# A change to a kernel

A Trainium2 kernel in Tile for eight cores. Each change is traced through the code before it is run; then its result is given, and at the end why.

## The inputs

From the reference program:

~~~python
D_MODEL = 1024
BATCH = 1
SEQ = 512
DEPTH = 1
DEC_BATCH = 1
DEC_SEQ = 512
PAST_LEN = 128
GRID_W = 64
QBLK = 128
D_PLE = 256
EPS = 1e-6
H_A = 4
DH_A = 64
W_A = H_A * 2 * DH_A
H_B = 8
KV_B = 2
REP_B = H_B // KV_B
DH_B = 64
W_B = H_B * DH_B
ROPE_THETA = 10000.0
H_C = 8
DH_C = 64
W_C = H_C * DH_C
NA_ROWS = 8
NA_COLS = 16
T5_BUCKETS = 32
T5_MAX_DIST = 128
IN_SIZES = (
    2 * H_A * DH_A, 2 * H_A * DH_A, W_A, W_A,
    W_B, KV_B * DH_B, KV_B * DH_B, W_B,
    W_C, W_C, W_C, W_C,
    3 * D_MODEL,
)
IN_W = sum(IN_SIZES)
kernel_name = "hybrid_diff_gqa_natten_encoder"
_drawn_inputs = setup_float32
def setup_float32(seed: int = 0) -> dict:
    key = jax.random.key(0)
    ks = jax.random.split(key, 20)
    f32 = jnp.float32
    def nrm(k, shape, scale):
        return jax.random.normal(k, shape, f32) * scale
    return {
        "x_prompt": nrm(ks[0], (BATCH, SEQ, D_MODEL), 1.0),
        "x_sample": nrm(ks[1], (DEC_BATCH, DEC_SEQ, D_MODEL), 1.0),
        "p_prompt": nrm(ks[2], (DEPTH, BATCH, SEQ, D_PLE), 1.0),
        "p_sample": nrm(ks[3], (DEPTH, DEC_BATCH, DEC_SEQ, D_PLE), 1.0),
        "t5_table": nrm(ks[4], (T5_BUCKETS, 2 * H_A), 0.2),
        "pre_norm_g": 1.0 + nrm(ks[5], (DEPTH, D_MODEL), 0.1),
        "w_in": nrm(ks[6], (DEPTH, D_MODEL, IN_W), D_MODEL ** -0.5),
        "lambda_qk": nrm(ks[7], (DEPTH, 4, DH_A), 0.1),
        "subln_g": 1.0 + nrm(ks[8], (DEPTH, 2 * DH_A), 0.1),
        "q_norm_g": 1.0 + nrm(ks[9], (DEPTH, DH_B), 0.1),
        "k_norm_g": 1.0 + nrm(ks[10], (DEPTH, DH_B), 0.1),
        "na_rpb": nrm(ks[11], (DEPTH, H_C, 2 * NA_ROWS - 1, 2 * NA_COLS - 1), 0.2),
        "w_branch_a": nrm(ks[12], (DEPTH, W_A, D_MODEL), W_A ** -0.5),
        "w_branch_b": nrm(ks[13], (DEPTH, W_B, D_MODEL), W_B ** -0.5),
        "w_branch_c": nrm(ks[14], (DEPTH, W_C, D_MODEL), W_C ** -0.5),
        "w_out": nrm(ks[15], (DEPTH, D_MODEL, D_MODEL), D_MODEL ** -0.5),
        "post_norm_g": 1.0 + nrm(ks[16], (DEPTH, D_MODEL), 0.1),
        "w_ple_proj": nrm(ks[17], (DEPTH, D_PLE, D_MODEL), D_PLE ** -0.5),
        "w_ple_gate": nrm(ks[18], (DEPTH, D_MODEL, D_MODEL), D_MODEL ** -0.5),
    }
def setup_float32(seed=0):
    import zlib
    import numpy as np
    out = dict(_drawn_inputs(seed))
    spreads = {}
    factors = {'q_norm_g': 8.0, 'k_norm_g': 8.0, 'na_rpb': 3.795}
    for name, (base, spread) in spreads.items():
        noise = np.random.default_rng([zlib.crc32(name.encode()), seed]).standard_normal(out[name].shape)
        drawn = base * np.exp(spread * noise) if base else spread * noise
        out[name] = __import__('jax').numpy.asarray(drawn.astype(out[name].dtype))
    for name, factor in factors.items():
        out[name] = (out[name] * factor).astype(out[name].dtype)
    return out
def setup_inputs():
    return {k: jnp.asarray(v).astype(jnp.bfloat16) for k, v in setup_float32(0).items()}
~~~

## The kernel

This version passes the check below.

~~~python
import math
import numpy as np
import concourse.bass as bass
from concourse import mybir
BF = mybir.dt.bfloat16
F32 = mybir.dt.float32
ACTF = mybir.ActivationFunctionType
ALU = mybir.AluOpType
AX = mybir.AxisListType
GROUPS = [list(range(8))]
EPS = 1e-6
NEG = -1e30
def input_shard_spec():
    return {}
def _t5_onehot():
    rel = np.arange(-511, 512)
    nb, max_exact = 16, 8
    ret = np.where(rel > 0, nb, 0)
    n = np.abs(rel)
    nf = np.maximum(n, 1).astype(np.float32)
    large = max_exact + (
        np.log(nf / np.float32(max_exact)) / np.float32(math.log(128 / max_exact)) * np.float32(nb - max_exact)
    ).astype(np.int32)
    large = np.minimum(large, nb - 1)
    bucket = ret + np.where(n < max_exact, n, large)
    oh = np.zeros((32, 1024), np.float32)
    oh[bucket, np.arange(1023)] = 1.0
    return oh
def _rope():
    t = np.arange(512)
    row, col = (t // 64).astype(np.float32), (t % 64).astype(np.float32)
    inv = np.float32(10000.0) ** (-np.arange(16, dtype=np.float32) / np.float32(16))
    ang = np.stack([row[:, None] * inv, col[:, None] * inv], axis=1)
    ang = np.stack([ang, ang], axis=2)
    cos, sin = np.cos(ang), np.sin(ang).copy()
    sin[:, :, 0, :] *= -1.0
    return cos.reshape(512, 64), sin.reshape(512, 64)
def _np_bf16(a):
    return np.asarray(a).astype(mybir.dt.np(BF))
def kernel(tc, ins, outs):
    nc = tc.nc
    xp, xs = ins["x_prompt"], ins["x_sample"]
    w_in = ins["w_in"]
    pid = nc.partition_id()
    s = pid % 2
    j = pid // 2
    kvg = pid // 4
    ident_d = nc.inline_tensor(_np_bf16(np.eye(128)), name="c_ident")
    oh_d = nc.inline_tensor(_np_bf16(_t5_onehot()), name="c_onehot")
    cos, sin = _rope()
    rope_np = np.stack([cos, sin], axis=1).reshape(4, 128, 2, 64).transpose(1, 2, 0, 3)
    rope_d = nc.inline_tensor(np.ascontiguousarray(rope_np.astype(np.float32)), name="c_rope")
    qc = np.arange(64)
    sc = np.clip(qc - 8, 0, 48)
    ok = (qc[None, :] >= sc[:, None]) & (qc[None, :] < sc[:, None] + 16)
    cm = np.where(ok, 0.0, NEG)[::-1]
    cmask_d = nc.inline_tensor(_np_bf16(np.concatenate([cm, cm], 0)), name="c_cmask")
    scr_a = nc.dram_tensor("scr_a", [2, 1024], BF)
    scr_c = nc.dram_tensor("scr_c", [2, 576], BF)
    zpad_d = nc.inline_tensor(_np_bf16(np.zeros((2, 48))), name="c_zpad")
    zpad2_d = nc.inline_tensor(_np_bf16(np.zeros((2, 63))), name="c_zpad2")
    with (
        tc.sbuf_pool(name="cst", bufs=1) as cp,
        tc.sbuf_pool(name="wrk", bufs=2) as wk,
        tc.psum_pool(name="ps", bufs=2) as ps,
    ):
        with tc.manual_schedule(engines={mybir.EngineType.SP, mybir.EngineType.Pool}):
            ident = cp.tile([128, 128], BF, name="ident")
            nc.sync.dma_start(out=ident[:], in_=ident_d[:, :])
            xt = cp.tile([128, 4, 1024], BF, name="xt", tag="s0")
            for rb in range(4):
                nc.sync.dma_start(out=xt[:, rb, :], in_=xp[0, rb * 128:(rb + 1) * 128, :], cond=(s == 0))
                nc.sync.dma_start(out=xt[:, rb, :], in_=xs[0, rb * 128:(rb + 1) * 128, :], cond=(s != 0))
            t5t = cp.tile([32, 2], BF, name="t5t")
            oh = cp.tile([32, 1024], BF, name="oh", tag="thg")
            preg = cp.tile([128, 8], BF, name="preg")
            gq = cp.tile([128, 4, 64], BF, name="gq")
            with nc.allow_non_contiguous_dma(reason="small"):
                nc.gpsimd.dma_start(out=t5t[:], in_=ins["t5_table"][:, bass.ds(j * 2, 2)])
                nc.gpsimd.dma_start(out=oh[:], in_=oh_d[:, :])
                nc.sync.dma_start(out=preg[:], in_=ins["pre_norm_g"][0, :].rearrange("(k p) -> p k", p=128))
            nc.gpsimd.dma_start(
                out=scr_c[:, 48:513],
                in_=ins["na_rpb"][0, bass.ds(j * 2, 2), :, :].rearrange("h a b -> h (a b)"),
            )
            nc.gpsimd.dma_start(out=scr_c[:, 0:48], in_=zpad_d[:, :])
            nc.gpsimd.dma_start(out=scr_c[:, 513:576], in_=zpad2_d[:, :])
            def wslice(col, n):
                return w_in[0, :, bass.ds(col, n)].rearrange("(k p) n -> p k n", p=128)
            tcols = [j * 128, 512 + j * 128, 3328 + j * 128, 3840 + j * 128, 1536 + j * 128, 2816 + j * 128, 4864 + j * 128]
            wTall = cp.tile([128, 8, 8, 128], BF, name="wTall", tag="s1")
            wT = [wTall[:, i] for i in range(7)]
            wV = cp.tile([128, 8, 512], BF, name="wV", tag="s2")
            def ldT(i):
                nc.sync.dma_start(out=wT[i], in_=wslice(tcols[i], 128))
            nc.sync.dma_start(out=wV[:, :, 64:128], in_=wslice(2560 + kvg * 64, 64))
            nc.sync.dma_start(out=wV[:, :, 0:64], in_=wslice(2688 + kvg * 64, 64))
            nc.sync.dma_start(out=wV[:, :, 128:256], in_=wslice(2048 + j * 128, 128))
            fb = cp.tile([128, 2, 16, 64], BF, name="fb")
            for a in range(2):
                nc.gpsimd.memset(fb[:, :, 15 * a:15 * a + 1, :], 0.0)
                for h in range(2):
                    nc.gpsimd.dma_start(
                        out=fb[a * 64:(a + 1) * 64, h, a:a + 15, :],
                        in_=bass.AP(scr_c, h * 576, [[1, 64], [31, 15], [1, 64]]),
                    )
            rope = cp.tile([128, 2, 4, 64], F32, name="rope", tag="mT")
            nc.gpsimd.dma_start(out=rope[:], in_=rope_d[:, :, :, :])
            for i, nm in enumerate(["q_norm_g", "k_norm_g"]):
                nc.gpsimd.dma_start(out=gq[:, 2 * i, :], in_=ins[nm][0, :].partition_broadcast(128))
            cmask = cp.tile([128, 64], BF, name="cmask")
            nc.gpsimd.dma_start(out=cmask[:], in_=cmask_d[:, :])
            lam_in = cp.tile([128, 4, 64], BF, name="lam_in")
            nc.gpsimd.dma_start(out=lam_in[:], in_=ins["lambda_qk"][0, :, :].partition_broadcast(128))
            sgc = cp.tile([128, 1], BF, name="sgc")
            with nc.allow_non_contiguous_dma(reason="small"):
                nc.gpsimd.dma_start(out=sgc[:], in_=ins["subln_g"][0, :].unsqueeze(1))
            ldT(0)
            ldT(1)
            relp = [ps.tile([2, 512], F32, name="pj", bufs=2) for _ in range(2)]
            relb = cp.tile([2, 1024], BF, name="relb", tag="mtile")
            for c in range(2):
                nc.tensor.matmul(relp[c][:], lhsT=t5t[:], rhs=oh[:, c * 512:(c + 1) * 512], start=True, stop=True)
                nc.vector.tensor_copy(out=relb[:, c * 512:(c + 1) * 512], in_=relp[c][:])
            nc.sync.dma_start(out=scr_a[:, :], in_=relb[:])
            tz = cp.tile([128, 2, 896], BF, name="tz")
            nc.sync.dma_start(out=tz[:], in_=bass.AP(scr_a, 0, [[1, 128], [1024, 2], [1, 896]]))
            nc.sync.dma_start(out=wV[:, :, 256:384], in_=wslice(1024 + j * 128, 128))
            nc.sync.dma_start(out=wV[:, :, 384:512], in_=wslice(4352 + j * 128, 128))
            for i in (4, 5, 2, 3, 6):
                ldT(i)
            xo = cp.tile([128, 1024], BF, name="xo")
            po = cp.tile([128, 256], BF, name="po")
            for h, (xx, pp) in enumerate([(xp, ins["p_prompt"]), (xs, ins["p_sample"])]):
                nc.sync.dma_start(out=xo[h * 64:(h + 1) * 64, :], in_=xx[0, bass.ds(pid * 64, 64), :])
                nc.sync.dma_start(out=po[h * 64:(h + 1) * 64, :], in_=pp[0, 0, bass.ds(pid * 64, 64), :])
            wg = [cp.tile([128, 8, 512], BF, name=f"wg{c}", tag="s0" if c == 0 else f"wg{c}") for c in range(6)]
            wb = cp.tile([128, 12, 1024], BF, name="wb")
            for c in (1, 2, 3, 4, 5, 0):
                nc.sync.dma_start(
                    out=wg[c][:], in_=w_in[0, :, 5376 + c * 512:5376 + (c + 1) * 512].rearrange("(k p) n -> p k n", p=128)
                )
            for b, nm in enumerate(["w_branch_a", "w_branch_b", "w_branch_c"]):
                nc.sync.dma_start(out=wb[:, 4 * b:4 * b + 4, :], in_=ins[nm][0, :, :].rearrange("(k p) n -> p k n", p=128))
            nhalf = cp.tile([128, 16], F32, name="nhalf")
            nc.vector.memset(nhalf[:], -0.5)
            identf = cp.tile([128, 128], F32, name="identf")
            nc.gpsimd.tensor_copy(out=identf[:], in_=ident[:])
            preg32 = cp.tile([128, 8], F32, name="preg32")
            nc.vector.tensor_copy(out=preg32[:], in_=preg[:])
            v = cp.tile([128, 4, 5, 66], BF, name="v")
            nc.gpsimd.memset(v[:, :, 0:2, 64:66], 1.0)
            nc.gpsimd.memset(v[:, :, 2:5, 64:66], 2.0)
            def rsqrt(out, in_, n):
                nc.gpsimd.tensor_tensor(out=out, in0=in_, in1=nhalf[:, 0:n], op=ALU.pow)
            ssq = cp.tile([128, 8], F32, name="ssq")
            rx = cp.tile([128, 8], F32, name="rx")
            hT = cp.tile([128, 8, 512], BF, name="hT", tag="s3")
            def row_factor(src, i, eng):
                junk = wk.tile([128, 1024], BF, name="junk")
                if eng:
                    nc.scalar.activation(junk[:], src, ACTF.Square, accum_out=ssq[:, i:i + 1])
                else:
                    nc.vector.tensor_tensor_reduce(
                        out=junk[:], in0=src, in1=src, scale=1.0, scalar=0.0, op0=ALU.mult, op1=ALU.add,
                        accum_out=ssq[:, i:i + 1],
                    )
                nc.vector.tensor_scalar(
                    out=ssq[:, i:i + 1], in0=ssq[:, i:i + 1], scalar1=1.0 / 1024, scalar2=EPS, op0=ALU.mult, op1=ALU.add
                )
            flip = [0]
            def evac(out, in_):
                flip[0] ^= 1
                if flip[0]:
                    nc.scalar.copy(out=out, in_=in_)
                else:
                    nc.vector.tensor_copy(out=out, in_=in_)
            def xposed(src, dst, rows, act):
                for kg in range(2):
                    tp = ps.tile([128, 4, 128], BF, name="tp", bufs=2)
                    for k in range(4):
                        nc.tensor.transpose(tp[:, k, :], src[:, (kg * 4 + k) * 128:(kg * 4 + k + 1) * 128], ident[:])
                    if kg and act:
                        for k in range(4):
                            nc.scalar.activation(
                                dst[:, 4 + k, rows], tp[:, k, :], ACTF.Copy, scale=preg32[:, 4 + k:5 + k]
                            )
                    else:
                        nc.vector.tensor_tensor(
                            out=dst[:, kg * 4:kg * 4 + 4, rows], in0=tp[:],
                            in1=preg[:, kg * 4:kg * 4 + 4].unsqueeze(2).to_broadcast([128, 4, 128]), op=ALU.mult,
                        )
            for rb in range(4):
                xposed(xt[:, rb, :], hT, slice(rb * 128, (rb + 1) * 128), rb < 3)
            for rb in range(4):
                row_factor(xt[:, rb, :], rb, rb % 2 == 0)
            rsqrt(rx[:, 0:4], ssq[:, 0:4], 4)
            tabq = cp.tile([128, 2, 4, 2, 64], F32, name="tabq", tag="wpe")
            tabk = cp.tile([128, 2, 4, 64], F32, name="tabk")
            gsw = gq[:].rearrange("p (i c) (a h f) -> p i c a h f", c=2, a=2, h=2)
            for i in range(2):
                for hh in range(2):
                    nc.gpsimd.tensor_copy(out=gsw[:, i, 1, :, hh, :], in_=gsw[:, i, 0, :, 1 - hh, :])
            for c in range(2):
                for h in range(2):
                    nc.vector.scalar_tensor_tensor(
                        out=tabq[:, c, :, h, :], in0=rope[:, c], scalar=0.125,
                        in1=gq[:, c, :].unsqueeze(1).to_broadcast([128, 4, 64]), op0=ALU.mult, op1=ALU.mult,
                    )
                nc.gpsimd.tensor_tensor(
                    out=tabk[:, c], in0=rope[:, c], in1=gq[:, 2 + c, :].unsqueeze(1).to_broadcast([128, 4, 64]), op=ALU.mult
                )
            RB = cp.tile([128, 512], F32, name="RB", tag="x1T")
            rps = ps.tile([128, 512], F32, name="pj", bufs=2)
            for rb in range(4):
                nc.tensor.matmul(rps[:, rb * 128:(rb + 1) * 128], lhsT=rx[:, rb:rb + 1].to_broadcast([128, 128]), rhs=identf[:], start=True, stop=True)
            nc.scalar.copy(out=RB[:], in_=rps[:])
            bqk = cp.tile([128, 4, 192], F32, name="bqk", tag="x1")
            bk, bq = bqk[:, :, 0:64], bqk[:, :, 64:192]
            def token_proj(rb, part):
                p = ps.tile([128, 512], F32, name="pj", bufs=2)
                c = part * 256
                for k in range(8):
                    nc.tensor.matmul(
                        p[:, 0:256], lhsT=hT[:, k, rb * 128:(rb + 1) * 128], rhs=wV[:, k, c:c + 256],
                        start=(k == 0), stop=(k == 7),
                    )
                if part == 0:
                    nc.scalar.activation(bqk[:, rb, :], p[:, 64:256], ACTF.Copy, scale=rx[:, rb:rb + 1])
                    nc.vector.tensor_scalar(
                        out=v[:, rb, 2, 0:64], in0=p[:, 0:64], scalar1=rx[:, rb:rb + 1], scalar2=None, op0=ALU.mult
                    )
                else:
                    pv4 = p[:, 0:256].rearrange("p (g d) -> p g d", d=64)
                    nc.scalar.activation(v[:, rb, 0:2, 0:64], pv4[:, 0:2], ACTF.Copy, scale=rx[:, rb:rb + 1])
                    nc.vector.tensor_scalar(
                        out=v[:, rb, 3:5, 0:64], in0=pv4[:, 2:4], scalar1=rx[:, rb:rb + 1], scalar2=None, op0=ALU.mult
                    )
            def projT(i):
                p = ps.tile([128, 512], F32, name="pj", bufs=2)
                for k in range(8):
                    nc.tensor.matmul(p[:], lhsT=wT[i][:, k, :], rhs=hT[:, k, :], start=(k == 0), stop=(k == 7))
                return p
            def proj_qk(i, scale, name, rev=0):
                p = projT(i)
                t = cp.tile([128, 512], BF, name=name)
                o, a, r = t[:], p[:], RB[:]
                if rev:
                    o, a, r = (z.rearrange("p (a b) -> p a b", b=rev) for z in (o, a, r))
                    o = o[:, :, ::-1]
                nc.vector.scalar_tensor_tensor(out=o, in0=a, scalar=scale, in1=r, op0=ALU.mult, op1=ALU.mult)
                return t
            ysend = [cp.tile([128, 512], BF, name=f"ysend{b}") for b in range(3)]
            yrecv = [cp.tile([128, 8, 64], BF, name=f"yrecv{b}") for b in range(3)]
            gT = [None] * 3
            def gate(b):
                p = projT(4 + b)
                gx = wk.tile([128, 512], BF, name="gx")
                nc.vector.tensor_tensor(out=gx[:], in0=p[:], in1=RB[:], op=ALU.mult)
                th = wk.tile([128, 512], BF, name="th")
                nc.scalar.activation(th[:], gx[:], ACTF.Tanh, scale=0.5)
                g = cp.tile([128, 512], BF, name=f"gT{b}")
                nc.vector.scalar_tensor_tensor(out=g[:], in0=th[:], scalar=1.0, in1=gx[:], op0=ALU.add, op1=ALU.mult)
                if b == 0:
                    nc.vector.tensor_scalar(out=g[:], in0=g[:], scalar1=sg4[:], scalar2=None, op0=ALU.mult)
                gT[b] = g
            def softmax_T(S, bias_ap, scale_ap=None):
                nmx = wk.tile([128, 1], F32, name="nmx", bufs=6)
                P = wk.tile([128, 512], BF, name="P", bufs=3)
                if bias_ap is not None:
                    t = wk.tile([128, 512], F32, name="t", tag="t", bufs=3)
                    nc.vector.tensor_tensor_reduce(
                        out=t[:], in0=S[:], in1=bias_ap, scale=-1.0, scalar=3.0e38, op0=ALU.add, op1=ALU.min,
                        accum_out=nmx[:],
                    )
                    nc.scalar.activation(P[:], t[:], ACTF.Exp, bias=nmx[:], scale=-1.0)
                else:
                    nc.vector.tensor_reduce(out=nmx[:], in_=S[:], axis=AX.X, op=ALU.max, negate=True)
                    nc.scalar.activation(P[:], S[:], ACTF.Exp, bias=nmx[:], scale=1.0)
                tp = ps.tile([128, 4, 128], BF, name="tp", bufs=2)
                for kb in range(4):
                    nc.tensor.transpose(tp[:, kb, :], P[:, kb * 128:(kb + 1) * 128], ident[:])
                PT = wk.tile([128, 4, 128], BF, name="PT", bufs=3)
                nc.vector.tensor_copy(out=PT[:], in_=tp[:])
                return PT
            def pv(PT, v, n):
                o = ps.tile([128, 132], F32, name="o", bufs=2)
                for kb in range(4):
                    nc.tensor.matmul(o[:, 0:n], lhsT=PT[:, kb, :], rhs=v(kb), start=(kb == 0), stop=(kb == 3))
                return o
            def finish(b, qb, yn):
                rev = [128, 128, 64][b]
                def rows(ap):
                    ap = ap.rearrange("p (a r) -> p a r", r=rev)
                    return ap if b == 1 else ap[:, :, ::-1]
                tp = ps.tile([128, 4, 128], BF, name="tp", bufs=2)
                nc.tensor.transpose(tp[:, 0, :], yn[:], ident[:])
                nc.vector.tensor_tensor(
                    out=rows(ysend[b][:, qb * 128:(qb + 1) * 128]), in0=tp[:, 0, :].rearrange("p (a r) -> p a r", r=rev),
                    in1=rows(gT[b][:, qb * 128:(qb + 1) * 128]), op=ALU.mult,
                )
            def exchange(b):
                with tc.collective(replica_groups=GROUPS, shared_outs=[yrecv[b][:]], sems=1, stream=f"y{b}") as cc:
                    (recv,) = cc.sems
                    inc = cc.remote_dma_broadcast_einops(
                        yrecv[b][:], ysend[b][:], remote_sem=recv, rearrange="R p (S r) -> S p R r", sizes={"r": 64}
                    )
                    cc.wait_inc(recv, inc, acquire=[yrecv[b][:]])
            def attn_A():
                for qb in range(4):
                    os_ = []
                    for m in range(2):
                        S = ps.tile([128, 512], F32, name="S", bufs=2)
                        nc.tensor.matmul(
                            S[:], lhsT=aqT[m * 64:(m + 1) * 64, qb * 128:(qb + 1) * 128], rhs=akT[m * 64:(m + 1) * 64, :],
                            start=True, stop=True,
                        )
                        off = 384 - 128 * qb
                        PT = softmax_T(S, tz[:, m, off:off + 512])
                        os_.append(pv(PT, lambda kb: v[:, kb, 0:2, 0:65], 130))
                    rl = wk.tile([128, 2], F32, name="rl")
                    for m in range(2):
                        nc.vector.reciprocal(out=rl[:, m:m + 1], in_=os_[m][:, 129:130])
                    nc.vector.tensor_tensor(out=rl[:, 1:2], in0=rl[:, 1:2], in1=lam[:], op=ALU.mult)
                    t1 = wk.tile([128, 128], F32, name="t1")
                    nc.scalar.activation(
                        t1[:].rearrange("p (g d) -> p g d", g=2),
                        os_[1][:, 0:130].rearrange("p (g d) -> p g d", g=2)[:, :, 0:64], ACTF.Copy, scale=rl[:, 1:2],
                    )
                    y = wk.tile([128, 128], F32, name="y")
                    nc.vector.scalar_tensor_tensor(
                        out=y[:].rearrange("p (g d) -> p g d", g=2),
                        in0=os_[0][:, 0:130].rearrange("p (g d) -> p g d", g=2)[:, :, 0:64], scalar=rl[:, 0:1],
                        in1=t1[:].rearrange("p (g d) -> p g d", g=2), op0=ALU.mult, op1=ALU.subtract,
                    )
                    ss = wk.tile([128, 1], F32, name="ss")
                    junk = wk.tile([128, 128], F32, name="junk2")
                    nc.vector.tensor_tensor_reduce(
                        out=junk[:], in0=y[:], in1=y[:], scale=1.0, scalar=0.0, op0=ALU.mult, op1=ALU.add, accum_out=ss[:]
                    )
                    nc.vector.tensor_scalar(
                        out=ss[:], in0=ss[:], scalar1=1.0 / 128, scalar2=EPS, op0=ALU.mult, op1=ALU.add
                    )
                    r = wk.tile([128, 1], F32, name="r")
                    rsqrt(r[:], ss[:], 1)
                    yn = wk.tile([128, 128], BF, name="yn")
                    nc.vector.tensor_scalar(out=yn[:], in0=y[:], scalar1=r[:], scalar2=None, op0=ALU.mult)
                    finish(0, qb, yn)
            def attn_BC(b, qk, v, bias):
                for qb in range(4):
                    yn = wk.tile([128, 128], BF, name="yn")
                    for h in range(2):
                        S = ps.tile([128, 512], F32, name="S", bufs=2)
                        ql, kr = qk(h)
                        nc.tensor.matmul(S[:], lhsT=ql[:, qb * 128:(qb + 1) * 128], rhs=kr, start=True, stop=True)
                        PT = softmax_T(S, bias(h, qb))
                        o = pv(PT, lambda kb: v(h, kb), 65)
                        rl = wk.tile([128, 1], F32, name="rl1")
                        nc.vector.reciprocal(out=rl[:], in_=o[:, 64:65])
                        nc.scalar.activation(yn[:, h * 64:(h + 1) * 64], o[:, 0:64], ACTF.Copy, scale=rl[:])
                    finish(b, qb, yn)
            for rb in range(4):
                token_proj(rb, 0)
            sqk = cp.tile([128, 4, 3], F32, name="sqk")
            sq = cp.tile([128, 4, 192], F32, name="sq", tag="thg")
            nc.vector.tensor_tensor(out=sq[:], in0=bqk[:], in1=bqk[:], op=ALU.mult)
            nc.vector.reduce_sum(out=sqk[:], in_=sq[:].rearrange("p a (h d) -> p a h d", d=64), axis=AX.X)
            nc.vector.tensor_scalar(out=sqk[:], in0=sqk[:], scalar1=1.0 / 64, scalar2=EPS, op0=ALU.mult, op1=ALU.add)
            rqk = cp.tile([128, 4, 3], F32, name="rqk")
            nc.gpsimd.tensor_tensor(
                out=rqk[:].rearrange("p a b -> p (a b)"), in0=sqk[:].rearrange("p a b -> p (a b)"), in1=nhalf[:, 0:12],
                op=ALU.pow,
            )
            def rope_apply(x, tab, n, rscale, name):
                t1 = cp.tile([128, 4, n], F32, name=f"rp{name}", tag={"q": "pe", "k": "rpk"}[name])
                t2 = cp.tile([128, 4, n], F32, name=f"rp2{name}", tag="rp2")
                for rb in range(4):
                    xv = x[:, rb].rearrange("p (g h f) -> p g h f", h=2, f=16)
                    sv = tab[1][:, rb].rearrange("p (g h f) -> p g h f", h=2, f=16)
                    tv = t2[:, rb].rearrange("p (g h f) -> p g h f", h=2, f=16)
                    for hh in range(2):
                        nc.gpsimd.tensor_tensor(
                            out=tv[:, :, hh, :], in0=xv[:, :, 1 - hh, :], in1=sv[:, :, hh, :], op=ALU.mult
                        )
                nc.vector.tensor_tensor(out=t1[:], in0=x, in1=tab[0], op=ALU.mult)
                nc.vector.tensor_tensor(out=t1[:], in0=t1[:], in1=t2[:], op=ALU.add)
                return t1
            kn = cp.tile([128, 4, 2, 64], BF, name="kn")
            k32 = rope_apply(bk, [tabk[:, c] for c in range(2)], 64, None, "k")
            nc.vector.tensor_tensor(out=k32[:], in0=k32[:], in1=rqk[:, :, 0:1].to_broadcast([128, 4, 64]), op=ALU.mult)
            nc.scalar.copy(out=kn[:, :, 0, :], in_=k32[:])
            nc.vector.tensor_tensor(out=kn[:, :, 1, :], in0=k32[:], in1=kn[:, :, 0, :], op=ALU.subtract)
            q32 = rope_apply(bq, [tabq[:, c].rearrange("p a h d -> p a (h d)") for c in range(2)], 128, None, "q")
            qn = [cp.tile([128, 4, 2, 64], BF, name=f"qn{h}", tag=f"yo{h}") for h in range(2)]
            for h in range(2):
                for dd in range(2):
                    nc.vector.tensor_tensor(
                        out=qn[h][:, :, dd, :], in0=q32[:, :, h * 64:(h + 1) * 64],
                        in1=rqk[:, :, 1 + h:2 + h].to_broadcast([128, 4, 64]), op=ALU.mult,
                    )
            def tok2T(src, name):
                tp = ps.tile([128, 4, 128], BF, name="tp", bufs=2)
                for rb in range(4):
                    nc.tensor.transpose(tp[:, rb, :], src[:, rb].rearrange("p h d -> p (h d)"), ident[:])
                t = cp.tile([128, 512], BF, name=name)
                nc.scalar.copy(out=t[:], in_=tp[:].rearrange("p a d -> p (a d)"))
                return t
            aqT = proj_qk(0, 0.125, "aqT", 128)
            akT = proj_qk(1, 1.0, "akT")
            for rb in range(4):
                token_proj(rb, 1)
            lprod = cp.tile([128, 2, 64], F32, name="lprod")
            lamv = lam_in[:].rearrange("p (a b) d -> p a b d", a=2)
            nc.gpsimd.tensor_tensor(out=lprod[:], in0=lamv[:, :, 0, :], in1=lamv[:, :, 1, :], op=ALU.mult)
            lsum = cp.tile([128, 2], F32, name="lsum")
            nc.vector.reduce_sum(out=lsum[:], in_=lprod[:], axis=AX.X)
            lexp = cp.tile([128, 2], F32, name="lexp")
            nc.scalar.activation(lexp[:], lsum[:], ACTF.Exp)
            lam = cp.tile([128, 1], F32, name="lam")
            nc.vector.scalar_tensor_tensor(
                out=lam[:], in0=lexp[:, 0:1], scalar=0.2, in1=lexp[:, 1:2], op0=ALU.add, op1=ALU.subtract
            )
            sg4 = cp.tile([128, 1], F32, name="sg4")
            nc.vector.tensor_scalar(out=sg4[:], in0=sgc[:], scalar1=0.4, scalar2=None, op0=ALU.mult)
            for h in range(2):
                nc.gpsimd.tensor_tensor(
                    out=fb[:, h], in0=fb[:, h], in1=cmask[:].unsqueeze(1).to_broadcast([128, 16, 64]), op=ALU.add
                )
            gate(0)
            attn_A()
            exchange(0)
            bkT = tok2T(kn, "bkT")
            bqT = [tok2T(qn[h], f"bqT{h}") for h in range(2)]
            gate(1)
            attn_BC(1, lambda h: (bqT[h][:], bkT[:]), lambda h, kb: v[:, kb, 2, 0:65], lambda h, qb: None)
            exchange(1)
            cqT = proj_qk(2, 0.125, "cqT", 64)
            ckT = proj_qk(3, 1.0, "ckT")
            gate(2)
            wpe = cp.tile([128, 2, 1024], BF, name="wpe")
            nc.sync.dma_start(out=wpe[:], in_=ins["w_ple_proj"][0, :, :].rearrange("(k p) n -> p k n", p=128))
            wo = cp.tile([128, 8, 1024], BF, name="wo", tag="s1")
            wpg = [cp.tile([128, 4, 1024], BF, name=f"wpg{i}", tag=f"s{2 + i}") for i in range(2)]
            nc.sync.dma_start(out=wo[:], in_=ins["w_out"][0, :, :].rearrange("(k p) n -> p k n", p=128))
            for i in range(2):
                nc.sync.dma_start(
                    out=wpg[i][:], in_=ins["w_ple_gate"][0, i * 512:(i + 1) * 512, :].rearrange("(k p) n -> p k n", p=128)
                )
            pgb = cp.tile([128, 1024], BF, name="pgb", tag="rp2")
            nc.sync.dma_start(out=pgb[:], in_=ins["post_norm_g"][0, :].partition_broadcast(128))
            attn_BC(
                2, lambda h: (cqT[h * 64:(h + 1) * 64, :], ckT[h * 64:(h + 1) * 64, :]),
                lambda h, kb: v[:, kb, 3 + h, 0:65],
                lambda h, qb: fb[:, h, 7 - 2 * qb:15 - 2 * qb, :].rearrange("p a k -> p (a k)"),
            )
            exchange(2)
            row_factor(xo[:], 4, True)
            rsqrt(rx[:, 4:5], ssq[:, 4:5], 1)
            rxh = cp.tile([128, 1], F32, name="rxh")
            nc.vector.tensor_scalar(out=rxh[:], in0=rx[:, 4:5], scalar1=0.5, scalar2=None, op0=ALU.mult)
            hTo = cp.tile([128, 8, 128], BF, name="hTo")
            xposed(xo[:], hTo, slice(0, 128), False)
            pT = cp.tile([128, 2, 128], BF, name="pT")
            tp = ps.tile([128, 4, 128], BF, name="tp", bufs=2)
            for k in range(2):
                nc.tensor.transpose(tp[:, k, :], po[:, k * 128:(k + 1) * 128], ident[:])
            nc.vector.tensor_copy(out=pT[:], in_=tp[:, 0:2, :])
            thg = cp.tile([128, 6, 512], BF, name="thg")
            for c in range(6):
                p = ps.tile([128, 512], F32, name="pj", bufs=2)
                for k in range(8):
                    nc.tensor.matmul(p[:], lhsT=hTo[:, k, :], rhs=wg[c][:, k, :], start=(k == 0), stop=(k == 7))
                nc.scalar.activation(thg[:, c, :], p[:], ACTF.Tanh, scale=rxh[:])
            pe = cp.tile([128, 2, 512], BF, name="pe")
            for c in range(2):
                p = ps.tile([128, 512], F32, name="pj", bufs=2)
                for k in range(2):
                    nc.tensor.matmul(
                        p[:], lhsT=pT[:, k, :], rhs=wpe[:, k, c * 512:(c + 1) * 512], start=(k == 0), stop=(k == 1)
                    )
                nc.scalar.activation(pe[:, c, :], p[:], ACTF.Copy, scale=0.5)
            mtile = cp.tile([128, 1024], BF, name="mtile")
            for c in range(2):
                acc = None
                for b in range(3):
                    p = ps.tile([128, 512], F32, name="pj", bufs=2)
                    for k in range(4):
                        nc.tensor.matmul(
                            p[:], lhsT=yrecv[b][:, 2 * k:2 * k + 2, :].rearrange("p a r -> p (a r)"),
                            rhs=wb[:, 4 * b + k, c * 512:(c + 1) * 512], start=(k == 0), stop=(k == 3),
                        )
                    pr = wk.tile([128, 512], BF, name="pr", bufs=4)
                    nc.vector.scalar_tensor_tensor(
                        out=pr[:], in0=thg[:, 2 * b + c, :], scalar=1.0, in1=p[:], op0=ALU.add, op1=ALU.mult
                    )
                    if b == 0:
                        acc = pr
                    elif b == 1:
                        a2 = wk.tile([128, 512], BF, name="a2")
                        nc.vector.tensor_tensor(out=a2[:], in0=acc[:], in1=pr[:], op=ALU.add)
                        acc = a2
                    else:
                        nc.vector.tensor_tensor(out=mtile[:, c * 512:(c + 1) * 512], in0=acc[:], in1=pr[:], op=ALU.add)
            def transpose_rows(src, name):
                t = cp.tile([128, 8, 128], BF, name=name)
                for kg in range(2):
                    tp = ps.tile([128, 4, 128], BF, name="tp", bufs=2)
                    for k in range(4):
                        nc.tensor.transpose(tp[:, k, :], src[:, (kg * 4 + k) * 128:(kg * 4 + k + 1) * 128], ident[:])
                    evac(t[:, kg * 4:kg * 4 + 4, :], tp[:])
                return t
            mT = transpose_rows(mtile, "mT")
            zs = cp.tile([128, 2], F32, name="zs")
            zp = []
            for c in range(2):
                p = ps.tile([128, 512], F32, name="pj", bufs=2)
                for k in range(8):
                    nc.tensor.matmul(
                        p[:], lhsT=mT[:, k, :], rhs=wo[:, k, c * 512:(c + 1) * 512], start=(k == 0), stop=(k == 7)
                    )
                junk = wk.tile([128, 512], BF, name="junk3")
                nc.scalar.activation(junk[:], p[:], ACTF.Square, accum_out=zs[:, c:c + 1])
                zp.append(p)
            zt = cp.tile([128, 1], F32, name="zt")
            nc.vector.tensor_tensor(out=zt[:], in0=zs[:, 0:1], in1=zs[:, 1:2], op=ALU.add)
            nc.vector.tensor_scalar(out=zt[:], in0=zt[:], scalar1=1.0 / 1024, scalar2=4 * EPS, op0=ALU.mult, op1=ALU.add)
            zr = cp.tile([128, 1], F32, name="zr")
            rsqrt(zr[:], zt[:], 1)
            x1 = cp.tile([128, 1024], BF, name="x1")
            for c in range(2):
                sl = slice(c * 512, (c + 1) * 512)
                t = wk.tile([128, 512], BF, name="zt1")
                nc.vector.scalar_tensor_tensor(
                    out=t[:], in0=zp[c][:], scalar=zr[:], in1=pgb[:, sl], op0=ALU.mult, op1=ALU.mult
                )
                nc.vector.tensor_tensor(out=x1[:, sl], in0=t[:], in1=xo[:, sl], op=ALU.add)
            x1T = transpose_rows(x1, "x1T")
            gath = []
            for c in range(2):
                sl = slice(c * 512, (c + 1) * 512)
                p = ps.tile([128, 512], F32, name="pj", bufs=2)
                for k in range(8):
                    nc.tensor.matmul(p[:], lhsT=x1T[:, k, :], rhs=wpg[k // 4][:, k % 4, sl], start=(k == 0), stop=(k == 7))
                th = wk.tile([128, 512], BF, name="th")
                nc.scalar.activation(th[:], p[:], ACTF.Tanh, scale=0.5)
                t = wk.tile([128, 512], BF, name="ft")
                nc.vector.scalar_tensor_tensor(
                    out=t[:], in0=th[:], scalar=1.0, in1=pe[:, c, :], op0=ALU.add, op1=ALU.mult
                )
                yo = cp.tile([128, 512], BF, name=f"yo{c}")
                nc.vector.tensor_tensor(out=yo[:], in0=t[:], in1=x1[:, sl], op=ALU.add)
                every = cp.tile([128, 8, 512], BF, name=f"every{c}", tag=["wg1", "wg2"][c])
                with tc.collective(replica_groups=GROUPS, shared_outs=[every[:]], sems=1, stream=f"o{c}") as cc:
                    (recv,) = cc.sems
                    inc = cc.remote_dma_broadcast_einops(every[:], yo[:], remote_sem=recv, repeat="R p f -> S p R f")
                    cc.wait_inc(recv, inc, acquire=[every[:]])
                for si in range(2):
                    nc.sync.dma_start(
                        out=outs[si][0, :, sl].rearrange("(r p) d -> p r d", p=64), in_=every[si * 64:(si + 1) * 64, :, :]
                    )
~~~

## The check

Each version is built for the chip and then run in the instruction-level simulator with its race detector on. The run must end, and the outputs must be finite and agree with the reference within bounds. A version can fail by a data race, a semaphore race, a deadlock, NaN or inf, wrong values, a read of memory that it has not written, or a refusal by the build. The simulator fills memory that was never written with NaN and refuses most reads of bytes that still belong to an earlier tile. Tile gives a tile its slot at its first write; tiles of one tag take their slots in the order in which the code first writes them, while other ready work may be reordered; a deadlock over slots is found when the kernel is built. The race detector takes semaphore waits and drains, with what follows from them, as order. Queue order serves between TensorE's matmuls and transposes, except in the row-tile case below; on another engine it does not order a compute instruction's write after an earlier compute instruction's read, whatever the distance. It also counts as data races, when nothing orders them, two engines on one PSUM bank and 32-partition quadrant, reads included; two matmuls from different row tiles of one tiling mode into one bank and quadrant; and two Pool instructions in which different Q7 cores both read or both write the same 16 partitions, the cores being counted from each operand's start partition. A wait on an engine's compute instruction covers its earlier compute instructions. Most reads of SBUF or PSUM bytes last written under another tensor's name are refused, padding included.

## Change 1, to the kernel above

~~~diff
--- before.py
+++ after.py
@@ -64,13 +64,13 @@
         tc.sbuf_pool(name="wrk", bufs=2) as wk,
         tc.psum_pool(name="ps", bufs=2) as ps,
     ):
+        xt = cp.tile([128, 4, 1024], BF, name="xt", tag="s0")
+        for rb in range(4):
+            d0 = nc.sync.dma_start(out=xt[:, rb, :], in_=xp[0, rb * 128:(rb + 1) * 128, :], cond=(s == 0))
+            d1 = nc.sync.dma_start(out=xt[:, rb, :], in_=xs[0, rb * 128:(rb + 1) * 128, :], cond=(s != 0))
         with tc.manual_schedule(engines={mybir.EngineType.SP, mybir.EngineType.Pool}):
             ident = cp.tile([128, 128], BF, name="ident")
-            nc.sync.dma_start(out=ident[:], in_=ident_d[:, :])
-            xt = cp.tile([128, 4, 1024], BF, name="xt", tag="s0")
-            for rb in range(4):
-                nc.sync.dma_start(out=xt[:, rb, :], in_=xp[0, rb * 128:(rb + 1) * 128, :], cond=(s == 0))
-                nc.sync.dma_start(out=xt[:, rb, :], in_=xs[0, rb * 128:(rb + 1) * 128, :], cond=(s != 0))
+            nc.gpsimd.dma_start(out=ident[:], in_=ident_d[:, :])
             t5t = cp.tile([32, 2], BF, name="t5t")
             oh = cp.tile([32, 1024], BF, name="oh", tag="thg")
             preg = cp.tile([128, 8], BF, name="preg")
@@ -78,7 +78,7 @@
             with nc.allow_non_contiguous_dma(reason="small"):
                 nc.gpsimd.dma_start(out=t5t[:], in_=ins["t5_table"][:, bass.ds(j * 2, 2)])
                 nc.gpsimd.dma_start(out=oh[:], in_=oh_d[:, :])
-                nc.sync.dma_start(out=preg[:], in_=ins["pre_norm_g"][0, :].rearrange("(k p) -> p k", p=128))
+                nc.gpsimd.dma_start(out=preg[:], in_=ins["pre_norm_g"][0, :].rearrange("(k p) -> p k", p=128))
             nc.gpsimd.dma_start(
                 out=scr_c[:, 48:513],
                 in_=ins["na_rpb"][0, bass.ds(j * 2, 2), :, :].rearrange("h a b -> h (a b)"),
~~~

### Trace

1. The diff, in order. Hunk 1a: the `xt` tile (tag `s0`) and its eight conditional loads move ahead of `with tc.manual_schedule(...)`, and their return values are bound to `d0` and `d1`. Hunk 1b: the `ident` load changes from `nc.sync` to `nc.gpsimd`. Hunk 2: the `preg` load changes from `nc.sync` to `nc.gpsimd`. No shape, tag, PSUM tile or explicit semaphore is altered.

2. Names in 1a. `d0` and `d1` are rebound on each trip and never read; no later line uses either name, so they add no edge. `cp`, `xp`, `xs` and `s` are all defined above the moved lines: the pools are opened in the enclosing `with`, and `s = pid % 2` comes from `pid`. `ident_d` stays defined above its load.

3. Writes to `xt`. At rb=0 both DMAs name `xt[:, 0, :]`, rows 0 to 127 of the source; at rb=1, rows 128 to 255; at rb=3, rows 384 to 511. The conditions `s == 0` and `s != 0` are complementary, so on core 0 `xp` lands and on core 1 `xs` lands. Does leaving the manual block allow the two writes of one slice to overlap? The Trainium skill's DMA page says two DMAs on one queue are not ordered in completion. Both lines write one tile region, however, and Tile records that write-after-write and makes the semaphore itself, inside or outside the block. The condition lets only one of them move data in any case. Every slice is written in full on each core.

4. Readers of `xt`: `xposed(xt[:, rb, :], hT, ...)` on TensorE and `row_factor(xt[:, rb, :], ...)` on ScalarE or VectorE. Both are in the block while the writer is outside. Is the dependency lost across that edge? The edge comes from the accesses to the tile, and the block names only the engines SP and Pool; readers on the other engines were scheduled by Tile before as well. The tile object is the same, so the reads wait for the DMAs.

5. Slot `s0`. Holders: `xt` first, `wg0` second, with one buffer. `xt` is still first written before `wg[0]`, which is loaded last in `for c in (1, 2, 3, 4, 5, 0)`. Can SP block on itself? The `wg[0]` DMA waits until the transposes and `row_factor` finish with `xt`. Those need `xt`, `ident`, `preg`/`preg32` and PSUM `tp`. The `xt` loads depend on nothing earlier, so they are ready at the start; nothing that SP holds behind `wg[0]` (`wb`, then later loads) feeds those readers. If the `xt` loads mix with the block's SP instructions, they still have no predecessor that waits for their readers.

6. `ident` on Pool. It becomes the first Pool DMA, with no input but DRAM. Size is [128, 128] bf16 with no cast, plain, so legal from GpSimd. Readers: every `nc.tensor.transpose(..., ident[:])` and `nc.gpsimd.tensor_copy(out=identf[:], in_=ident[:])`. The last is on the issuing engine itself; issuing a DMA does not complete it, so a completion wait is needed, and the tracked read after a DMA write supplies it. Pool then proceeds to `t5t`, which does not depend on TensorE, so no cycle forms.

7. `preg` on Pool. The rearranged source gives partition p the elements k*128+p, k = 0..7: 128*8 = 1024 two-byte runs. It stays inside `allow_non_contiguous_dma`. Does that overflow the Pool descriptor ring? 1024 pairs over 16 engines are 64 data descriptors per engine per side; the block's `fb` loads have 64*15 = 960 runs each, four times, on the same queue. The figure is of the same size. Source and destination dtypes are both bf16, so no cast or transpose is involved. The readers `preg32` and the VectorE multiply in `xposed` wait on the tile's write.

8. Pool order thereafter: `scr_c` writes, then the `fb` memsets and loads, then `rope`, `gq`, `cmask`. None waits on a consumer of `ident` or `preg`. The `rope` tile takes tag `mT` first, `oh` takes `thg` first, both as before. SP loses two loads, on which no other SP line relied for order: `scr_a` write then `tz` read is unchanged, and that DRAM dependency stays with its own lines.

9. Weighing. Values are identical, since the same bytes reach the same tiles. No write, wait or slot order is found to change in a way that creates a race or a cycle. The riskiest new access is the `xt` reads inside the block of data loaded outside it, closed by the dependency on `xt[:, rb, :]`. A small risk remains in how the builder treats SP instructions just before a manual region, which the lines do not show. The forecast is a pass.

Verdict before the run: it passes the check (chance of passing: 85 in 100).

### Result

The version passed the check.

## Why change 1 passed

A near version failed with a data race:

~~~text
concourse.bass_interp.WorkerRaceCondition: Worker process crashed during simulation: 1 (exit code 1), 3 (exit code 1), 5 (exit code 1)
Worker 1 raised bass_rust.RaceCondition: Single-core race (core 0)
READ(xt_110) without proper synchronization with prior op WRITE(xt_110) that updates DMAHW0_88 to 16, but this READ only waited on DMAHW0_88 >= 0. The prior op is SDMA packets on HWDGE queue of SP (qSPDynamicHW) engines 0,1,2,3,4,5,6,7,8,9,10,11,12,13,14,15 (#0 on engine 0).
[cut]
~~~

From that version to this one:

~~~diff
--- before.py
+++ after.py
@@ -69,5 +69,4 @@
             d0 = nc.sync.dma_start(out=xt[:, rb, :], in_=xp[0, rb * 128:(rb + 1) * 128, :], cond=(s == 0))
             d1 = nc.sync.dma_start(out=xt[:, rb, :], in_=xs[0, rb * 128:(rb + 1) * 128, :], cond=(s != 0))
-            tc.declare_no_dep(d1.ins, d0.ins, reason="one of the two runs")
         with tc.manual_schedule(engines={mybir.EngineType.SP, mybir.EngineType.Pool}):
             ident = cp.tile([128, 128], BF, name="ident")
~~~

The fragile place is the pair of conditional loads per slice: `d0` with `cond=(s == 0)` and `d1` with `cond=(s != 0)` both write `xt[:, rb, :]`, and on each core only one of them moves data. A reader such as `nc.tensor.transpose(..., src[...], ident[:])` in `xposed` must be ordered after whichever one ran.

In this version nothing tells Tile that the two are independent, so their write-after-write dependency on `xt` stands. Waiting on the later write then also covers the earlier one.

The near version differs only by `tc.declare_no_dep(d1.ins, d0.ins, reason="one of the two runs")`. Its message reports `READ(xt_110)` after `WRITE(xt_110)` that "updates DMAHW0_88 to 16", while the read "only waited on DMAHW0_88 >= 0". That write was on the SP queue, but its reader had no wait for it. So with the edge removed, a reader of `xt` was left without a wait for one of its loads. The message does not name the reader or say which of `d0` and `d1` that load is, but it gives core 0 for worker 1, and on core 0 `d0` is the one that moves data.

The deciding rule comes from the message together with the DMA page: a reader of what a DMA on the SP queue wrote needs a completion wait that covers that DMA. The result shows the simulator's verdict, not the chip's; the chip was not run.

The trace in hindsight. Step 3 decided it: Tile "records that write-after-write and makes the semaphore itself". Its question is whether the two writes can overlap; the near version's message reports a read after one of those writes, which lost its order when the same edge was removed. Step 4 closes the readers by the tile's accesses.

Recounted: 128*8 = 1024 runs, 1024/16 = 64 per engine, 64*15 = 960 runs per `fb` load, four loads. Step 3's remark that the condition "lets only one of them move data in any case" is true, but does not by itself order a reader after the one that ran; the edge does. Step 9's open doubt, SP instructions ahead of a manual region, is settled for this build by the pass.

To carry over. When two complementary conditional DMAs write the same tile slice, check that the write-after-write edge between them is kept: although only one moves data, later readers may depend on that edge to be ordered after the one that ran.
